# A change to a kernel

A Trainium2 kernel in Tile. Each change is traced through the code before it is run; then its result is given, and at the end why.

## The inputs

From the reference program:

~~~python
D_MODEL = 1024
BATCH = 1
SEQ = 1024
DEPTH = 2
GRID_W = 64
CTX_LEN = 256
N_MIXERS = 2
D_FF = 4 * D_MODEL
N_MOD = 6
NORM_EPS = 1e-6
MLA_HEADS = 8
MLA_NOPE = 128
MLA_ROPE = 64
MLA_V = 128
MLA_Q_RANK = 384
MLA_KV_RANK = 256
ROPE_BASE = 10000.0
Q_BLOCK = 128
GLA_HEADS = 4
GLA_DK = D_MODEL // 2 // GLA_HEADS
GLA_DV = D_MODEL // GLA_HEADS
GLA_GATE_RANK = 16
GLA_TAU = 16.0
GLA_CHUNK = 64
kernel_name = 'hybrid_mla_gla_diffusion_trunk'
_drawn_inputs = setup_inputs
def setup_inputs(seed: int = 0) -> dict:
    key = jax.random.key(seed)
    ks = jax.random.split(key, 32)
    D = D_MODEL
    n_a = (DEPTH + N_MIXERS - 1) // N_MIXERS
    n_b = DEPTH // N_MIXERS
    def nrm(k, shape, scale):
        return jax.random.normal(k, shape, jnp.float32) * scale
    return {
        'x': nrm(ks[0], (BATCH, SEQ, D), 1.0),
        'c': nrm(ks[1], (BATCH, D), 1.0),
        'ctx': nrm(ks[2], (BATCH, CTX_LEN, D), 1.0),
        'c_ctx': nrm(ks[3], (D,), 1.0),
        'ada_w': nrm(ks[4], (DEPTH, D, N_MOD * D), 0.5 * D ** -0.5),
        'ada_b': nrm(ks[5], (DEPTH, N_MOD * D), 0.02),
        'norm_g': 1.0 + nrm(ks[6], (DEPTH, 4, D), 0.02),
        'mlp_w1': nrm(ks[7], (DEPTH, D, D_FF), D ** -0.5),
        'mlp_w2': nrm(ks[8], (DEPTH, D_FF, D), D_FF ** -0.5),
        'mla_w_dq': nrm(ks[9], (n_a, D, MLA_Q_RANK), D ** -0.5),
        'mla_g_q': 1.0 + nrm(ks[10], (n_a, MLA_Q_RANK), 0.02),
        'mla_w_uq': nrm(ks[11], (n_a, MLA_Q_RANK, MLA_HEADS * (MLA_NOPE + MLA_ROPE)), MLA_Q_RANK ** -0.5),
        'mla_w_dkv': nrm(ks[12], (n_a, D, MLA_KV_RANK + MLA_ROPE), D ** -0.5),
        'mla_g_kv': 1.0 + nrm(ks[13], (n_a, MLA_KV_RANK), 0.02),
        'mla_w_ukv': nrm(ks[14], (n_a, MLA_KV_RANK, MLA_HEADS * (MLA_NOPE + MLA_V)), MLA_KV_RANK ** -0.5),
        'mla_w_o': nrm(ks[15], (n_a, MLA_HEADS * MLA_V, D), (MLA_HEADS * MLA_V) ** -0.5),
        'gla_w_q': nrm(ks[16], (n_b, D, GLA_HEADS * GLA_DK), D ** -0.5),
        'gla_w_k': nrm(ks[17], (n_b, D, GLA_HEADS * GLA_DK), D ** -0.5),
        'gla_w_v': nrm(ks[18], (n_b, D, GLA_HEADS * GLA_DV), D ** -0.5),
        'gla_w_r': nrm(ks[19], (n_b, D, GLA_HEADS * GLA_DV), D ** -0.5),
        'gla_w_gate1': nrm(ks[20], (n_b, 2, D, GLA_GATE_RANK), D ** -0.5),
        'gla_w_gate2': nrm(ks[21], (n_b, 2, GLA_GATE_RANK, GLA_HEADS * GLA_DK), GLA_GATE_RANK ** -0.5),
        'gla_b_gate': nrm(ks[22], (n_b, 2, GLA_HEADS * GLA_DK), 0.1),
        'gla_g_o': 1.0 + nrm(ks[23], (n_b, GLA_DV), 0.02),
        'gla_w_o': nrm(ks[24], (n_b, GLA_HEADS * GLA_DV, D), (GLA_HEADS * GLA_DV) ** -0.5),
    }
def setup_inputs(seed=0):
    import zlib
    import numpy as np
    out = dict(_drawn_inputs(seed))
    spreads = {}
    factors = {'norm_g': 2.887, 'mla_g_q': 8.0, 'mla_g_kv': 6.382, 'gla_b_gate': 3.213, 'gla_g_o': 8.0}
    for name, (base, spread) in spreads.items():
        noise = np.random.default_rng([zlib.crc32(name.encode()), seed]).standard_normal(out[name].shape)
        drawn = base * np.exp(spread * noise) if base else spread * noise
        out[name] = jnp.asarray(drawn.astype(out[name].dtype))
    for name, factor in factors.items():
        out[name] = (out[name] * factor).astype(out[name].dtype)
    return out
~~~

## The kernel

This version passes the check below. Parts that the changes do not touch are left out, as marked.

~~~python
from contextlib import ExitStack
from itertools import chain
import numpy as np
import concourse.bass as bass
import concourse.tile as tile
from concourse import mybir
from concourse.masks import make_identity
F32 = mybir.dt.float32
F32R = mybir.dt.float32r
U8 = mybir.dt.uint8
AF = mybir.ActivationFunctionType
ALU = mybir.AluOpType
AX = mybir.AxisListType
PSUM = bass.MemoryType.PSUM
DRAM = bass.MemoryType.DRAM
P = 128
D = 1024
KT = D // P
CTX = 256
SEQ = 1024
T = CTX + SEQ
NT = T // P
FF = 4096
FT = FF // P
NP = FT // 2
EPS = 1e-6
GRID_W = 64
HEADS = 8
QR = 384
KVR = 256
GH = 4
BLK_ORDER = (1, 0, 2)
BLK = ((0, 256), (256, 512), (768, 512))
LAT_ORDER = (2, 3, 4, 5, 0, 1, 6, 7)
VEC_ADA, VEC_G, VEC_GQ, VEC_GKV, VEC_GO, NVEC = 0, 96, 160, 163, 165, 167
SHUF = list(range(16, 32)) + list(range(0, 16))
EXP_LN_SET = 6
FILL = (3, 3, 3, 2, 2, 2, 2, 2, 1, 2, 1, 2, 1, 1, 0, 0, 0, 4, 4, 4, 4)
def bits(ap):
    return ap.bitcast(F32)
class Trunk:
    def __init__(self, ctx, tc, I, out, stop=None):
        self.tc, self.nc, self.I, self.out = tc, tc.nc, I, out
        self.n = 0
        nc = self.nc
        self.const = ctx.enter_context(tc.tile_pool(name="const", bufs=1))
        self.dram = ctx.enter_context(tc.tile_pool(name="dram", bufs=1, space=DRAM))
        self.psp = ctx.enter_context(tc.tile_pool(name="psp", bufs=8, space=PSUM))
        def const(name, shape, dt=F32):
            return self.const.tile(shape, dt, name=name)
        self.vec = const("vec", [P, NVEC])
        nc.sync.dma_start(self.vec, I["vec"])
        self.ident = const("ident", [P, P])
        make_identity(nc, self.ident)
        self.ones = const("ones", [P, P])
        nc.vector.memset(self.ones, 1.0)
        self.eps = const("eps", [P, 1])
        nc.vector.memset(self.eps, EPS)
        self.vec1 = const("vec1", [P, 96])
        nc.vector.tensor_scalar(out=self.vec1, in0=self.vec[:, 0:96], scalar1=1.0, scalar2=None, op0=ALU.add)
        self.coef = {}
        for l in range(2):
            for s in range(2):
                for m in range(6):
                    if l == 1 and s == 1 and m > 1:
                        continue
                    self.coef[l, s, m] = const(f"m{l}{s}{m}", [P, KT])
        def dram(name, shape):
            return self.dram.tile(shape, F32, name=name)
        self.x_scr = dram("x_scr", [KT, P, T])
        self.o_scr = dram("o_scr", [HEADS, P, T])
        self.hid_scr = [dram(f"hid{l}", [NP, 7, P, 512]) for l in range(2)]
        self.hidc_scr = dram("hidc", [FT, P, CTX])
        self.v_scr = dram("v_scr", [NT, P, D])
        self.r_scr = dram("r_scr", [8, P, KT, P])
        self.g_scr = dram("g_scr", [2, NT, P, 512])
        self.q_scr = dram("q_scr", [8, P, GH, P])
        self.k_scr = dram("k_scr", [NT, P, GH, P])
        self.c_scr = dram("c_scr", [P, D])
        self.a_scr = dram("a_scr", [2, 8, P, 512])
# ... lines 81 to 83 left out
        with tc.tile_pool(name="pa", bufs=1) as pa:
# ... lines 85 to 88 left out
        with tc.tile_pool(name="pb", bufs=1) as pb:
            self.pool = pb
            self.bufs = {"m": 56, "c": 16, "w": 14, "stg": 8, "s": 4, "t": 9, "y": 24}
            self.after_attention(stop)
    def exp_ln_tables(self):
        ins = self.nc.scalar.add_instruction(mybir.InstLoadActFuncSet(
            name=self.nc.get_next_instruction_name(), act_func_set_id=EXP_LN_SET, ins=[], outs=[],
            engine=mybir.EngineType.Activation))
        self.tc.keep_in_program_order(ins)
    def slot(self, tag, w, dt=F32):
        self.n += 1
        full = {"c": 256, "y": 8, "ada": D}.get(tag, 512)
        x = self.pool.tile([P, full], dt, name=f"{tag}{self.n}", tag=tag, bufs=self.bufs[tag])
        return x[:, :w]
    def m(self, w=512, dt=F32):
        return self.slot("m" if w > 256 or self.bufs["c"] == 1 else "c", w, dt)
    def t(self, w=512, dt=F32):
        return self.slot("t", w, dt)
    def tiny(self, w):
        return self.slot("y", w)
    def ps(self, w=512):
        self.n += 1
        return self.psp.tile([P, 512], F32, name=f"ps{self.n}", tag="ps")[:, :w]
    def sub(self, eng, out, a, hi):
        eng.tensor_tensor(out=out, in0=a, in1=bits(hi), op=ALU.subtract)
    def split(self, src, hi, lo, eng=None):
        self.nc.scalar.copy(hi, src)
        self.sub(eng or self.nc.gpsimd, lo, src, hi)
    def msplit(self, src, w=512, eng=None):
        hi, lo = self.m(w, F32R), self.m(w, F32R)
        self.split(src, hi, lo, eng)
        return hi, lo
    def load(self, src, tag="stg"):
        x = self.slot(tag, src.shape[-1])
        ins = self.nc.sync.dma_start(x, src)
        if tag in ("m", "s"):
            self.tc.keep_in_program_order(ins)
        return x
    def wsplit(self, src, eng=None):
        w = src.shape[-1]
        hi, lo = self.slot("w", w, F32R), self.slot("w", w, F32R)
        self.split(src, hi, lo, eng)
        return hi, lo
    def weight(self, src, eng=None):
        return self.wsplit(self.load(src), eng)
    def alternate(self):
        self.turn ^= 1
        return self.nc.gpsimd if self.turn else self.nc.vector
    def mm3(self, ps, lhs, rhs, first, last):
        mm = self.nc.tensor.matmul
        mm(ps, lhs[0], rhs[0], start=first, stop=False)
        mm(ps, lhs[0], rhs[1], start=False, stop=False)
        mm(ps, lhs[1], rhs[0], start=False, stop=last)
    @staticmethod
    def cols(x, a, n=P):
        return tuple(y[:, a:a + n] for y in x)
    def ada(self, l, s, m, k, pool=False, pinned=False):
        nc = self.nc
        pin = self.tc.keep_in_program_order if pinned else (lambda x: x)
# ... lines 148 to 157 left out
    def ada_halves(self, n):
        nc = self.nc
        for _ in range(n):
# ... lines 161 to 170 left out
            self.ada_fix(l, 0, m, k)
    def ada_fix(self, l, s, m, k):
        nc = self.nc
        c = self.co(l, s, m, k)
        o = l * 48 + m * KT + k
        if m in (0, 3):
            nc.vector.tensor_tensor(out=c, in0=c, in1=self.vec[:, o:o + 1], op=ALU.add)
            return
        which = {1: 0, 2: 1, 4: 2, 5: 3}[m]
        bias = self.vec1 if m in (1, 4) else self.vec
        go = VEC_G + (l * 4 + which) * KT + k
        nc.vector.scalar_tensor_tensor(out=c, in0=c, scalar=bias[:, o:o + 1], in1=self.vec[:, go:go + 1],
                                       op0=ALU.add, op1=ALU.mult)
    def ada_some(self, todo, n, **how):
        while n > 0 and todo:
            self.ada(*todo.pop(0), **how)
            n -= 1
    def co(self, l, s, m, k):
        return self.coef[l, s, m][:, k:k + 1]
    def sumsq(self, acc, src, first, w, eng=None):
        nc = self.nc
        if first:
            nc.scalar.activation(acc, src, AF.Square)
        else:
            sq = self.t(w)
            nc.scalar.activation(sq, src, AF.Square)
            (eng or nc.vector).tensor_tensor(out=acc, in0=acc, in1=sq, op=ALU.add)
    def rstd(self, acc, w, n):
        nc = self.nc
        tot = self.ps(w)
        nc.tensor.matmul(tot, self.ones, acc, start=True, stop=True)
        v, r = acc, self.m(w)
        nc.scalar.activation(v, tot, AF.Identity, bias=self.eps, scale=1.0 / n)
        nc.scalar.activation(r, v, AF.Ln)
        nc.scalar.activation(r, r, AF.Exp, scale=-0.5)
        nc.vector.scalar_tensor_tensor(out=v, in0=v, scalar=-0.5, in1=r, op0=ALU.mult, op1=ALU.mult)
        nc.vector.tensor_tensor(out=v, in0=v, in1=r, op=ALU.mult)
        nc.vector.scalar_tensor_tensor(out=r, in0=v, scalar=1.5, in1=r, op0=ALU.add, op1=ALU.mult)
        return r
    def modulate(self, src, rs, A, B, w):
        nc = self.nc
        u = self.t(w)
        nc.vector.scalar_tensor_tensor(out=u, in0=src, scalar=A, in1=rs, op0=ALU.mult, op1=ALU.mult)
        hi, lo = self.m(w, F32R), self.m(w, F32R)
        nc.scalar.activation(hi, u, AF.Identity, bias=B)
        nc.vector.scalar_tensor_tensor(out=lo, in0=u, scalar=B, in1=bits(hi), op0=ALU.add, op1=ALU.subtract)
        return hi, lo
    def mla(self, pa):
        nc, I, tc = self.nc, self.I, self.tc
        self.keep = pa
        self.bufs = {"k512": 24, "k256": 12}
        self.cq, self.ckv, self.kr = {}, {}, {}
        with tc.tile_pool(name="p1", bufs=1) as p1:
            self.pool = p1
            self.bufs.update({"m": 36, "c": 1, "w": 12, "stg": 4, "t": 7, "ada": 3, "y": 1})
            self.load_silu()
            self.low_rank_inputs()
        with tc.tile_pool(name="p2", bufs=1) as p2:
            self.pool = p2
            self.bufs.update({"m": 44, "c": 14, "w": 6, "stg": 2, "t": 4, "ada": 2, "y": 24})
            self.load_silu()
            self.ada_near = [(0, s, m, k) for m in (2, 3, 4) for s in (0, 1) for k in range(KT)]
            self.ada_far = [(l, 1, m, k) for l, m in ((0, 5), (1, 1), (1, 0)) for k in range(KT)]
            self.ada_late = [(l, m, k) for l, m in ((0, 5), (1, 1), (1, 0), (1, 2), (1, 3), (1, 4), (1, 5)) for k in range(KT)]
            self.heads()
    def load_silu(self):
        self.cs = self.pool.tile([P, 2, D], F32, name="cs")
    def silu(self, i):
        self.nc.sync.dma_start(self.cs[:, i], self.I["cb"][:, i])
        self.nc.scalar.activation(self.cs[:, i], self.cs[:, i], AF.Silu)
    def kept(self, w):
        self.n += 1
        return self.keep.tile([P, w], F32R, name=f"k{self.n}", tag=f"k{w}", bufs=self.bufs[f"k{w}"])
    def ksplit(self, src, w, eng=None):
        hi, lo = self.kept(w), self.kept(w)
        self.split(src, hi, lo, eng)
        return hi, lo
    def low_rank_inputs(self):
        nc, I = self.nc, self.I
        gq = [self.vec[:, VEC_GQ + i:VEC_GQ + i + 1] for i in range(3)]
        gkv = [self.vec[:, VEC_GKV + i:VEC_GKV + i + 1] for i in range(2)]
        xs, rs, raws = {}, {}, {}
        junk = self.pool.tile([P, D], F32, name="junk")
        def load_x(b):
            t0, w = BLK[b]
            xs[b] = []
            for k in range(KT):
                x = self.m(w)
                nc.sync.dma_start(x, I["xT"][k, :, t0:t0 + w])
                xs[b].append(x)
        def stats(b):
            w = BLK[b][1]
            acc = self.m(w)
            for k in range(KT):
                self.sumsq(acc, xs[b][k], k == 0, w, nc.gpsimd if b == 0 else nc.vector)
            rs[b] = self.rstd(acc, w, D)
        def lowrank(ps, gs, n, w):
            acc = self.m(w)
            for i, p in enumerate(ps):
                self.sumsq(acc, p, i == 0, w)
            r = self.rstd(acc, w, n)
            res = []
            for p, g in zip(ps, gs):
                nc.vector.scalar_tensor_tensor(out=p, in0=p, scalar=g, in1=r, op0=ALU.mult, op1=ALU.mult)
                res.append(self.ksplit(p, w))
            return res
        def ada_both(k):
            for m in (1, 0):
                w = self.slot("ada", D)
                nc.sync.dma_start(w, I["adaT"][0, m * KT + k])
                nc.vector.tensor_tensor_reduce(out=junk, in0=w, in1=self.cs[:, 0], scale=1.0, scalar=0.0,
                                               op0=ALU.mult, op1=ALU.add, accum_out=self.co(0, 0, m, k))
                self.ada_fix(0, 0, m, k)
                if m == 0:
                    nc.gpsimd.tensor_tensor(out=w, in0=w, in1=self.cs[:, 1], op=ALU.mult)
                    nc.scalar.activation(w, w, AF.Copy, accum_out=self.co(0, 1, m, k))
                else:
                    nc.vector.tensor_tensor_reduce(out=w, in0=w, in1=self.cs[:, 1], scale=1.0, scalar=0.0,
                                                   op0=ALU.mult, op1=ALU.add, accum_out=self.co(0, 1, m, k))
                self.ada_fix(0, 1, m, k)
        def kv_part(b):
            w = BLK[b][1]
            self.ckv[b] = lowrank(raws[b][3:5], gkv, KVR, w)
            self.kr[b] = self.ksplit(self.rope(raws[b][5], b, w), w)
        def q_part(b):
            self.cq[b] = lowrank(raws[b][0:3], gq, QR, BLK[b][1])
        def block(b, also):
            w = BLK[b][1]
            s = 1 if b == 0 else 0
            pss = [self.ps(w) for _ in range(6)]
            for k in range(KT):
                if b == 1:
                    ada_both(k)
                ww = [self.weight(I["wd"][k, :, i * 384:i * 384 + 384]) for i in range(2)]
                h = self.modulate(xs[b][k], rs[b], self.co(0, s, 1, k), self.co(0, s, 0, k), w)
                for n in range(6):
                    self.mm3(pss[n], self.cols(ww[n // 3], (n % 3) * P), h, k == 0, k == KT - 1)
                for f, args in also.get(k, ()):
                    f(*args)
            raws[b] = []
            for i, p in enumerate(pss):
                raw = self.m(w)
                nc.scalar.copy(raw, p)
                raws[b].append(raw)
        self.silu(0)
        load_x(1)
        self.silu(1)
        self.exp_ln_tables()
        stats(1)
        block(1, {4: [(load_x, (2,))], 6: [(stats, (2,))]})
        block(2, {1: [(load_x, (0,)), (kv_part, (1,))], 3: [(stats, (0,))], 4: [(q_part, (1,))]})
        block(0, {1: [(kv_part, (2,))], 4: [(q_part, (2,))]})
        kv_part(0)
        q_part(0)
    def rope(self, raw, b, w):
        nc, I = self.nc, self.I
        if b == 0:
            return raw
        c = slice(BLK[b][0] - CTX, BLK[b][0] - CTX + w)
        cos, sin = self.load(I["cos"][:, c], "t"), self.load(I["sin"][:, c], "t")
        sh = self.t(w)
        nc.vector.stream_shuffle(out=sh, in_=raw, mask=SHUF)
        nc.vector.tensor_tensor(out=raw, in0=raw, in1=cos, op=ALU.mult)
        nc.gpsimd.tensor_tensor(out=sh, in0=sh, in1=sin, op=ALU.mult)
        nc.vector.tensor_tensor(out=raw, in0=raw, in1=sh, op=ALU.add)
        return raw
    def evac(self, ps, w, scale=None):
        hi, lo = self.m(w, F32R), self.m(w, F32R)
        if scale is None:
            self.nc.scalar.copy(hi, ps)
            self.sub(self.nc.vector, lo, ps, hi)
        else:
            self.nc.scalar.mul(hi, ps, scale)
            self.nc.vector.scalar_tensor_tensor(out=lo, in0=ps, scalar=scale, in1=bits(hi), op0=ALU.mult,
                                                op1=ALU.subtract)
        return hi, lo
    def head_items(self, h):
        nc, I = self.nc, self.I
        scale = 192.0 ** -0.5
        st = self.st[h] = {"k": {}, "q": {}, "qr": {}}
        wk = self.weight(I["wk"][h])
        for b in (1, 2, 0):
            ps = self.ps(BLK[b][1])
            for k in range(2):
                self.mm3(ps, self.cols(wk, k * P), self.ckv[b][k], k == 0, k == 1)
            st["k"][b] = self.evac(ps, BLK[b][1])
            yield
        if h % 2 == 0:
            self.pair_r = {}
            wr = self.weight(I["wr"][h // 2])
        wq = self.weight(I["wq"][h])
        for b in (1, 2, 0):
            w = BLK[b][1]
            if h % 2 == 0:
                ps = self.ps(w)
                for k in range(3):
                    self.mm3(ps, self.cols(wr, k * P), self.cq[b][k], k == 0, k == 2)
                y = self.m(w)
                nc.scalar.mul(y, ps, scale)
                y = self.rope(y, b, w)
                qa, qb = self.m(w, F32R), self.m(w, F32R)
                nc.scalar.copy(qa[0:64], y[0:64])
                self.sub(nc.vector, qa[64:128], y[0:64], qa[0:64])
                nc.scalar.copy(qb[64:128], y[64:128])
                self.sub(nc.vector, qb[0:64], y[64:128], qb[64:128])
                self.pair_r[b] = (qa, qb)
                yield
            st["qr"][b] = self.pair_r[b][h % 2]
            ps = self.ps(w)
            for k in range(3):
                self.mm3(ps, self.cols(wq, k * P), self.cq[b][k], k == 0, k == 2)
            st["q"][b] = self.evac(ps, w, scale)
            yield
    def v_items(self, p):
        wv = self.weight(self.I["wv"][p])
        self.vs = []
        for j in range(0, NT, 2):
            ps = self.ps()
            for i in range(2):
                b = 0 if j < 2 else 1 if j < 6 else 2
                o = (j + i) * P - BLK[b][0]
                for k in range(2):
                    self.mm3(ps[:, i * 256:i * 256 + 256], self.cols(self.ckv[b][k], o), self.cols(wv, k * 256, 256),
                             k == 0, k == 1)
            self.vs.append(self.evac(ps, 512))
            yield
    def heads(self):
        self.st = {}
        for i in range(2):
            self.silu(i)
        for i in range(2):
            self.nc.sync.dma_start(self.c_scr[:, i * 512:i * 512 + 512], self.cs[:, 0, i * 512:i * 512 + 512])
        self.exp_ln_tables()
        for _ in self.head_items(0):
            pass
        for _ in self.v_items(0):
            pass
        prev = None
        for h in range(HEADS):
            nxt = self.head_items(h + 1) if h + 1 < HEADS else iter(())
            for ci, c in enumerate(((1, 0), (1, 256), (2, 0), (2, 256), (0, 0))):
                pt = self.scores(self.st[h], c)
                if prev:
                    self.attend(*prev)
                    prev = None
                if ci == 0 and h % 2 == 0 and h:
                    for _ in self.v_items(h // 2):
                        pass
                for _ in range(2 if ci < 4 else 9):
                    next(nxt, None)
                self.ada_some(self.ada_near, 1 + (ci & 1), pinned=True)
                self.ada_some(self.ada_far, 1, pool=True, pinned=True)
                prev = (h, self.vs, self.transposes(pt, c), c)
        self.attend(*prev)
        self.ada_some(self.ada_near, 1000)
        self.ada_some(self.ada_far, 1000, pool=True)
    def scores(self, st, c):
        nc = self.nc
        qb, o = c
# ... lines 430 to 432 left out
        qr = st["qr"][qb]
        last = self.ps()
        res = []
# ... lines 436 to 466 left out
    def transposes(self, p, c):
        nc = self.nc
        res = []
# ... lines 470 to 482 left out
        return res
    def attend(self, h, vs, pt, c):
        ps = self.ps(256)
        n = 2 * len(pt)
        for j in range(n):
            v = self.cols(vs[j // 2], (j % 2) * 256 + (h % 2) * P)
            self.mm3(ps, v, self.cols(pt[j // 2], (j % 2) * 256, 256), j == 0, j == n - 1)
        y = self.t(256)
        self.nc.scalar.copy(y, ps)
        t0 = BLK[c[0]][0] + c[1]
        self.nc.sync.dma_start(self.o_scr[h, :, t0:t0 + 256], y)
    def after_attention(self, stop):
        I = self.I
        self.bg, self.credit = [], 0.0
        self.cl = self.pool.tile([P, D], F32, name="cl")
# ... lines 498 to 509 left out
    def tick(self, us):
        self.credit = min(self.credit + us, 30.0) if self.bg else 0.0
        while self.bg and self.credit > 0:
            us = next(self.bg[0], None)
            if us is None:
                self.bg.pop(0)
            else:
                self.credit -= us
    def drain(self, done=lambda: False):
        while self.bg and not done():
            if next(self.bg[0], None) is None:
                self.bg.pop(0)
    def out_proj(self, *a):
        res = []
        self.run(self.out_items(res, *a))
        return res
    def out_items(self, res, l, b, wname, src, off, xsrc):
        t0, w = BLK[b]
        o = [self.msplit(self.load(src[k, :, t0 - off:t0 - off + w]), w, self.alternate()) for k in range(KT)]
        ys = []
        acc = self.m(512)[:, :w]
# ... lines 531 to 544 left out
    def residual_norm(self, *a):
        res = []
        self.bg.append(self.residual_norm_steps(res, *a))
        return res
    def residual_norm_steps(self, res, l, b, ys, acc, xsrc, gate, A=None, B=None, whole=False):
        nc = self.nc
        t0, w = BLK[b]
        s = 1 if b == 0 else 0
        xs = [self.load(xsrc[k, :, t0:t0 + w], "s") for k in range(4)]
# ... lines 554 to 584 left out
    def tt(self, eng, out, a, b, op):
        eng.tensor_tensor(out=out, in0=a, in1=b, op=op)
    def mlp(self, l, h):
# ... lines 588 to 602 left out
        C = {}
# ... lines 604 to 606 left out
        res = {}
        for g in range(NP // 4):
            self.down_group(l, g, C, yc)
        res[2] = self.end_norm(l, 2, [C[q, n] for q in ("12", "22") for n in range(4)], nxt)
        self.down_tail(l, C, yc)
        res[1] = self.end_norm(l, 1, [C[q, n] for q in ("11", "21") for n in range(4)], nxt)
# ... lines 613 to 615 left out
    def end_norm(self, l, b, ys, nxt):
        w = BLK[b][1]
        acc = self.m(512)[:, :w]
        for k in range(KT):
            self.sumsq(acc, ys[k], k == 0, w)
        return self.residual_norm(l, b, ys, acc, self.x_scr, 5, *nxt)
    def sq_relu(self, ps, w):
        r = self.t(w)
        self.nc.scalar.activation(r, ps, AF.Relu)
        self.nc.vector.scalar_tensor_tensor(out=r, in0=ps, scalar=0.0, in1=r, op0=ALU.max, op1=ALU.mult)
        return r
    def up_ctx_part(self, f, ws, hc):
        ps = self.ps(CTX)
        for k in range(KT):
            self.mm3(ps, self.cols(ws[k // 4], (k % 4) * P), hc[k], k == 0, k == KT - 1)
        self.nc.sync.dma_start(self.hidc_scr[f], self.sq_relu(ps, CTX))
    def strassen_x(self, x):
        V = self.nc.vector
        return {"11": [self.msplit(x[k], 512, V) for k in range(4)],
                "21": [self.msplit(x[k], 512, V) for k in range(4, 8)]}
    def strassen_y(self, ops, x, y):
        V, Pl, S = self.nc.vector, self.nc.gpsimd, ALU.subtract
        ops.update({n: [] for n in ("T1", "T2", "T3", "T4", "22")})
        for k in range(4):
            t1, t2, t3, t4 = (self.t() for _ in range(4))
            self.tt(Pl, t1, y[k], x[k], S)
            self.tt(V, t2, y[k + 4], t1, S)
            self.tt(Pl, t3, y[k + 4], y[k], S)
            self.tt(Pl, t4, x[k + 4], t2, S)
            for n, t in (("22", y[k + 4]), ("T2", t2), ("T1", t1), ("T3", t3), ("T4", t4)):
                ops[n].append(self.msplit(t, 512, V))
    def product(self, A, B):
        ps = self.ps()
        for k in range(4):
            self.mm3(ps, self.cols(A, k * P), B[k], k == 0, k == 3)
        return ps
    def square_relu(self, c):
        self.nc.scalar.activation(c, c, AF.Relu)
        self.nc.scalar.activation(c, c, AF.Square)
    def top_left(self, w, B):
        a, c = self.t(), self.t()
        self.nc.scalar.copy(a, self.product(w["11"], B["11"]))
        self.tt(self.nc.vector, c, self.product(w["12"], B["21"]), a, ALU.add)
        return a, c
    def up_early(self, l, p, B, hc):
        V = self.nc.vector
        w = {n: self.weight(self.I["w1"][l, 2 * p, i], V) for i, n in enumerate(("11", "12"))}
        a, c11 = self.top_left(w, B)
        self.nc.sync.dma_start(self.a_scr[l, p], a)
        self.square_relu(c11)
        self.nc.sync.dma_start(self.hid_scr[l][p, 0], c11)
        if hc:
            self.up_ctx_part(2 * p, (w["11"], w["12"]), hc)
            self.up_ctx_part(2 * p + 1, [self.weight(self.I["w1"][l, 2 * p + 1, i], V) for i in range(2)], hc)
    def up_pair(self, l, p, B, hc, early):
        nc, I = self.nc, self.I
# ... lines 672 to 694 left out
        ps = self.product(w["S2"], B["T2"])
# ... lines 696 to 698 left out
        ps = self.product(w["S3"], B["T3"])
        self.tt(V, c21, ps, c12, ALU.add)
        ps = self.product(w["S1"], B["T1"])
        self.tt(V, c22, ps, c21, ALU.add)
        self.tt(V, c12, ps, c12, ALU.add)
        ps = self.product(w["S4"], B["22"])
# ... lines 705 to 707 left out
        ps = self.product(w["22"], B["T4"])
# ... lines 709 to 712 left out
        def put(i, x):
            nc.sync.dma_start(out[i], x)
# ... lines 715 to 726 left out
        put(6, t4)
    def w2(self, l, f, i, tag="stg"):
        return self.load(self.I["mlp_w2"][l, f * P:(f + 1) * P, i * 512:i * 512 + 512], tag)
    def wsplits(self, xs):
        return [self.wsplit(x, self.alternate()) for x in xs]
    def hidden(self, l, g, i):
        return [self.msplit(self.load(self.hid_scr[l][p, i]), 512, self.nc.vector) for p in range(4 * g, 4 * g + 4)]
    def hidden_ctx(self, fs):
        return [self.msplit(self.load(self.hidc_scr[f]), CTX, self.nc.vector) for f in fs]
    def ctx_part(self, yc, W, n0, hc):
        for n in range(4):
            ps = self.ps(CTX)
            for i in range(4):
                self.mm3(ps, self.cols(W[i], n * P), hc[i], i == 0, i == 3)
            self.into_ctx(yc, n0 + n, ps)
    def down_group(self, l, g, C, yc):
        nc = self.nc
        V, Pl = nc.vector, nc.gpsimd
        add, subtract = ALU.add, ALU.subtract
        f1 = [8 * g + 2 * i for i in range(4)]
        f2 = [f + 1 for f in f1]
        def phase(A, i, *into):
            B = self.hidden(l, g, i)
            for n in range(4):
                ps = self.ps()
                for j in range(4):
                    self.mm3(ps, self.cols(A[j], n * P), B[j], j == 0, j == 3)
                for q, op in into:
                    if (q, n) in C:
                        self.tt(V, C[q, n], C[q, n], ps, op)
                    else:
                        C[q, n] = self.m()
                        nc.scalar.mul(C[q, n], ps, 1.0 if op == add else -1.0)
# ... lines 760 to 788 left out
    def down_tail(self, l, C, yc):
        add = ALU.add
        for i, q in ((0, "11"), (1, "21")):
            pss = [self.ps() for _ in range(4)]
            for g in range(NP // 4):
                f2 = [8 * g + 2 * j + 1 for j in range(4)]
                w = self.wsplits([self.w2(l, f, i) for f in f2])
                B = self.hidden(l, g, 5 + i)
# ... lines 797 to 806 left out
    def into_ctx(self, yc, n, ps):
        if n in yc:
            self.tt(self.nc.vector, yc[n], yc[n], ps, ALU.add)
        else:
            yc[n] = self.ymem[n // 2][:, (n % 2) * CTX:(n % 2) * CTX + CTX]
            self.nc.scalar.copy(yc[n], ps)
    def gla(self, h):
        nc, I = self.nc, self.I
# ... lines 815 to 826 left out
    def ready(self, x):
        self.drain(lambda: len(x) == KT)
    @staticmethod
    def run(items):
        for _ in items:
            pass
    def gate_weights(self):
        nc, I = self.nc, self.I
        self.gs, tails = [], []
        for d in range(2):
            g2 = self.load(I["gate2"][:, d])
            gs, tail = self.m(512, F32R), self.m(512, F32R)
            nc.scalar.copy(gs, g2)
            nc.vector.tensor_tensor(out=gs[64:96], in0=g2[64:96], in1=bits(gs[64:96]), op=ALU.subtract)
            nc.vector.tensor_tensor(out=tail[96:128], in0=g2[96:128], in1=bits(gs[96:128]), op=ALU.subtract)
            nc.gpsimd.dma_start(gs[97:98], tail[97:98])
            self.gs.append(gs)
    def gate_items(self, h, b):
        nc = self.nc
        t0, w = BLK[b]
        wg = [self.weight(self.I["gate1"][i]) for i in range(2)]
        ps = self.ps(w)
        for k in range(KT):
            self.mm3(ps, self.cols(wg[k // 4], (k % 4) * P), h[k], k == 0, k == KT - 1)
        st = self.m(512, F32R)[:, :w]
# ... lines 852 to 866 left out
    def proj(self, name, n, h, w):
        ws = [self.weight(self.I[name][n, i], self.alternate()) for i in range(2)]
        self.tick(w * 0.01)
        ps = self.ps(w)
        for k in range(KT):
            self.mm3(ps, self.cols(ws[k // 4], (k % 4) * P), h[k], k == 0, k == KT - 1)
        return ps
    def by_token_tile(self, scr, j0, n, y):
        m = y.shape[-1] // P
        self.nc.sync.dma_start(scr[j0:j0 + m, :, n].rearrange("j p t -> p j t"), self.g4(y))
    def head_proj(self, h, b):
        t0, w = BLK[b]
        for n in range(GH):
            y = self.t(w)
            self.nc.scalar.copy(y, self.proj("gla_wk", n, h, w))
            self.by_token_tile(self.k_scr, t0 // P, n, y)
            yield
            if b:
                y = self.t(w)
                self.nc.scalar.mul(y, self.proj("gla_wq", n, h, w), float(P) ** -0.5)
                self.by_token_tile(self.q_scr, (b - 1) * 4, n, y)
                yield
    def swish_items(self, h, b):
        nc = self.nc
        for n in range(KT):
            ps = self.proj("gla_wr", n, h, 512)
            e = self.t()
            nc.scalar.activation(e, ps, AF.Exp, scale=-1.0)
            nc.scalar.activation(e, e, AF.Ln, bias=1.0)
            nc.scalar.activation(e, e, AF.Exp, scale=-1.0)
            self.tt(nc.vector, e, ps, e, ALU.mult)
            self.by_token_tile(self.r_scr, (b - 1) * 4, n, e)
            yield
    def value_items(self, h, b, m):
        t0, w = BLK[b]
# ... lines 902 to 918 left out
    def g4(self, x):
        return x.rearrange("p (h t) -> p h t", t=P)
    def scan(self, fill):
        nc, I = self.nc, self.I
# ... lines 923 to 939 left out
        st = {}
        outs, z1 = [], []
        seen = set()
        def front(i):
            if i < len(steps):
                s, d, j = steps[i]
                st[i] = self.scan_front(d, j, s, cm[:, d * 130:d * 130 + 130])
        def scores(i):
            if i < len(steps):
                s, d, j = steps[i]
                self.scan_scores(st[i], d, j, s, mask[:, d * 512:d * 512 + 512], am[d])
# ... lines 951 to 973 left out
    def scan_front(self, d, j, s, cm):
# ... lines 975 to 983 left out
        ex = self.pool.tile([P, GH, 2], F32, name=f"ex{self.n}", tag="y", bufs=self.bufs["y"])
# ... lines 985 to 1000 left out
        st = {"ex": ex, "kt": kt}
# ... lines 1002 to 1082 left out
        nc.scalar.activation(r, r, AF.Exp, scale=-0.5)
# ... lines 1084 to 1103 left out
def rope_tables():
    half = 32
    inv = (np.float32(10000.0) ** (-np.arange(0, half, 2, dtype=np.float32) / np.float32(half))).astype(np.float32)
    pos = np.concatenate([np.arange(P) + P * t for t in LAT_ORDER])
    row = (pos // GRID_W).astype(np.float32)
    col = (pos % GRID_W).astype(np.float32)
    ar = (row[:, None] * inv).astype(np.float32)
    ac = (col[:, None] * inv).astype(np.float32)
    cr, sr, cc, sc = (f(a).astype(np.float32).T for a in (ar, ac) for f in (np.cos, np.sin))
    cos = np.concatenate([cr, cr, cc, cc], 0)
    sin = np.concatenate([-sr, sr, -sc, sc], 0)
    return np.concatenate([cos, cos], 0), np.concatenate([sin, sin], 0)
# ... lines 1116 to 1128 left out
def layout(i):
    f = np.ascontiguousarray
    A = {}
# ... lines 1132 to 1141 left out
    wq = i["mla_w_uq"][0].reshape(3, P, HEADS, 192)
    A["wq"] = f(wq[..., :P].transpose(2, 1, 0, 3).reshape(HEADS, P, 3 * P))
    A["wr"] = f(wq[..., P:].reshape(3, P, 4, P).transpose(2, 1, 0, 3).reshape(4, P, 3 * P))
    wk = i["mla_w_ukv"][0].reshape(2, P, HEADS, 2, P)
# ... lines 1146 to 1152 left out
        A[n] = f(i[src][0].reshape(2, 4, P, -1, P).transpose(3, 0, 2, 1, 4).reshape(-1, 2, P, 512))
# ... lines 1154 to 1167 left out
def build(nc, A, dbg=None, stop=None):
    I = {n: nc.dram_tensor(f"in_{n}", a.shape, mybir.dt.from_np(a.dtype), kind="ExternalInput").ap()
         for n, a in A.items()}
    out = nc.dram_tensor("out_0", (KT, P, SEQ), F32, kind="ExternalOutput").ap()
    with tile.TileContext(nc, schedule_with_timeline_sim=True) as tc, ExitStack() as ctx:
        Trunk(ctx, tc, I, out, stop)
def kernel(**inputs):
    import concourse.bacc as bacc
    from concourse.bass_utils import run_bass_kernel_spmd
    A = layout({n: np.asarray(a) for n, a in inputs.items()})
    nc = bacc.Bacc("TRN2", target_bir_lowering=False, num_devices=1)
    build(nc, A)
    r = run_bass_kernel_spmd(nc, [{f"in_{n}": a for n, a in A.items()}], core_ids=[0])
    o = r.results[0]["out_0"].reshape(D, 8, P)
    out = np.empty((8, P, D), np.float32)
    out[list(LAT_ORDER)] = o.transpose(1, 2, 0)
    return out.reshape(1, SEQ, D)
~~~

## The check

Each version is built for the chip and then run in the instruction-level simulator with its race detector on. The run must end, and the outputs must be finite and agree with the reference within bounds. A version can fail by a data race, a semaphore race, a deadlock, NaN or inf, wrong values, a read of memory that it has not written, or a refusal by the build. The simulator fills memory that was never written with NaN and refuses most reads of bytes that still belong to an earlier tile. Tile gives a tile its slot at its first write; tiles of one tag take their slots in the order in which the code first writes them, while other ready work may be reordered; a deadlock over slots is found when the kernel is built. The race detector takes semaphore waits and drains, with what follows from them, as order. Queue order serves between TensorE's matmuls and transposes, except in the row-tile case below; on another engine it does not order a compute instruction's write after an earlier compute instruction's read, whatever the distance. It also counts as data races, when nothing orders them, two engines on one PSUM bank and 32-partition quadrant, reads included; two matmuls from different row tiles of one tiling mode into one bank and quadrant; and two Pool instructions in which different Q7 cores both read or both write the same 16 partitions, the cores being counted from each operand's start partition. A wait on an engine's compute instruction covers its earlier compute instructions. Most reads of SBUF or PSUM bytes last written under another tensor's name are refused, padding included.

## Change 1, to the kernel above

~~~diff
--- before.py
+++ after.py
@@ -62,9 +62,12 @@
         for l in range(2):
             for s in range(2):
                 for m in range(6):
-                    if l == 1 and s == 1 and m > 1:
+                    if (l, m) == (0, 0) or l == 1 and s == 1 and m > 1:
                         continue
                     self.coef[l, s, m] = const(f"m{l}{s}{m}", [P, KT])
+        self.shift0 = const("shift0", [P, KT, 2])
+        for s in range(2):
+            self.coef[0, s, 0] = self.shift0[:, :, s]
         def dram(name, shape):
             return self.dram.tile(shape, F32, name=name)
         self.x_scr = dram("x_scr", [KT, P, T])
@@ -216,31 +219,24 @@
         nc.vector.scalar_tensor_tensor(out=lo, in0=u, scalar=B, in1=bits(hi), op0=ALU.add, op1=ALU.subtract)
         return hi, lo
     def mla(self, pa):
-        nc, I, tc = self.nc, self.I, self.tc
         self.keep = pa
-        self.bufs = {"k512": 24, "k256": 12}
-        self.cq, self.ckv, self.kr = {}, {}, {}
-        with tc.tile_pool(name="p1", bufs=1) as p1:
+        self.bufs = {"k512": 24, "k256": 12, "m": 38, "c": 14, "w": 8, "stg": 3, "t": 5, "ada": 3, "y": 24}
+        with self.tc.tile_pool(name="p1", bufs=1) as p1:
             self.pool = p1
-            self.bufs.update({"m": 36, "c": 1, "w": 12, "stg": 4, "t": 7, "ada": 3, "y": 1})
-            self.load_silu()
+            self.cs = p1.tile([P, 2, D], F32, name="cs")
+            self.cq, self.ckv, self.kr, self.st = {}, {}, {}, {}
             self.low_rank_inputs()
-        with tc.tile_pool(name="p2", bufs=1) as p2:
-            self.pool = p2
-            self.bufs.update({"m": 44, "c": 14, "w": 6, "stg": 2, "t": 4, "ada": 2, "y": 24})
-            self.load_silu()
             self.ada_near = [(0, s, m, k) for m in (2, 3, 4) for s in (0, 1) for k in range(KT)]
             self.ada_far = [(l, 1, m, k) for l, m in ((0, 5), (1, 1), (1, 0)) for k in range(KT)]
-            self.ada_late = [(l, m, k) for l, m in ((0, 5), (1, 1), (1, 0), (1, 2), (1, 3), (1, 4), (1, 5)) for k in range(KT)]
+            self.ada_late = [(l, m, k) for l, m in ((0, 5), (1, 1), (1, 0), (1, 2), (1, 3), (1, 4), (1, 5))
+                             for k in range(KT)]
             self.heads()
-    def load_silu(self):
-        self.cs = self.pool.tile([P, 2, D], F32, name="cs")
     def silu(self, i):
         self.nc.sync.dma_start(self.cs[:, i], self.I["cb"][:, i])
         self.nc.scalar.activation(self.cs[:, i], self.cs[:, i], AF.Silu)
-    def kept(self, w):
+    def kept(self, w, dt=F32R):
         self.n += 1
-        return self.keep.tile([P, w], F32R, name=f"k{self.n}", tag=f"k{w}", bufs=self.bufs[f"k{w}"])
+        return self.keep.tile([P, w], dt, name=f"k{self.n}", tag=f"k{w}", bufs=self.bufs[f"k{w}"])
     def ksplit(self, src, w, eng=None):
         hi, lo = self.kept(w), self.kept(w)
         self.split(src, hi, lo, eng)
@@ -249,21 +245,60 @@
         nc, I = self.nc, self.I
         gq = [self.vec[:, VEC_GQ + i:VEC_GQ + i + 1] for i in range(3)]
         gkv = [self.vec[:, VEC_GKV + i:VEC_GKV + i + 1] for i in range(2)]
-        xs, rs, raws = {}, {}, {}
-        junk = self.pool.tile([P, D], F32, name="junk")
-        def load_x(b):
+        acc, rs, raws = {}, {}, {}
+        pinned = self.tc.keep_in_program_order
+        wb = self.const.tile([P, 6, 2], F32, name="wb")
+        def x_part(b, k):
             t0, w = BLK[b]
-            xs[b] = []
-            for k in range(KT):
-                x = self.m(w)
-                nc.sync.dma_start(x, I["xT"][k, :, t0:t0 + w])
-                xs[b].append(x)
+            x = self.kept(w, F32)
+            pinned(nc.sync.dma_start(x, I["xT"][k, :, t0:t0 + w]))
+            if k == 0:
+                acc[b] = self.m(w)
+            res = self.msplit(x, w)
+            self.sumsq(acc[b], x, k == 0, w)
+            return res
         def stats(b):
-            w = BLK[b][1]
-            acc = self.m(w)
-            for k in range(KT):
-                self.sumsq(acc, xs[b][k], k == 0, w, nc.gpsimd if b == 0 else nc.vector)
-            rs[b] = self.rstd(acc, w, D)
+            rs[b] = self.rstd(acc[b], BLK[b][1], D)
+        def ada_lat_ctx(m, k):
+            w, u = self.slot("ada", D), self.slot("ada", D)
+            pinned(nc.sync.dma_start(w, I["adaT"][0, m * KT + k]))
+            nc.vector.tensor_tensor_reduce(out=u, in0=w, in1=self.cs[:, 0], scale=1.0, scalar=0.0,
+                                           op0=ALU.mult, op1=ALU.add, accum_out=self.co(0, 0, m, k))
+            self.ada_fix(0, 0, m, k)
+            if k % 2:
+                nc.vector.tensor_tensor_reduce(out=w, in0=w, in1=self.cs[:, 1], scale=1.0, scalar=0.0,
+                                               op0=ALU.mult, op1=ALU.add, accum_out=self.co(0, 1, m, k))
+            else:
+                nc.gpsimd.tensor_tensor(out=w, in0=w, in1=self.cs[:, 1], op=ALU.mult)
+                nc.scalar.activation(w, w, AF.Copy, accum_out=self.co(0, 1, m, k))
+            self.ada_fix(0, 1, m, k)
+        def weights(k, new):
+            res = []
+            for i, n in enumerate((512, 256)):
+                w = new()[:, :n]
+                pinned(nc.sync.dma_start(w, I["wd"][k, :, i * 512:i * 512 + n]))
+                res.append(w)
+            return res
+        def scaled(ws, s, k, new):
+            A = self.co(0, s, 1, k)
+            hi, lo, rest = (new() for _ in range(3))
+            for w, h, l in zip(ws, (hi, rest[:, 0:256]), (lo, rest[:, 256:512])):
+                nc.scalar.mul(h, w, A)
+                nc.vector.scalar_tensor_tensor(out=l, in0=w, scalar=A, in1=bits(h), op0=ALU.mult, op1=ALU.subtract)
+            whole = [(hi[:, n * P:n * P + P], lo[:, n * P:n * P + P]) for n in range(4)]
+            return whole + [(rest[:, n * P:n * P + P], rest[:, 256 + n * P:256 + n * P + P]) for n in range(2)]
+        def again(k):
+            ps = self.ps(12)
+            ws = weights(k, lambda: self.kept(512, F32))
+            for n in range(6):
+                nc.tensor.matmul(ps[:, 2 * n:2 * n + 2], ws[n // 4][:, n % 4 * P:n % 4 * P + P], self.shift0[:, k],
+                                 start=True, stop=True)
+            ctx_held[k] = scaled(ws, 1, k, lambda: self.m(512, F32R) if k < 6 else self.slot("w", 512, F32R))
+            flat = wb.rearrange("p n s -> p (n s)")
+            if k == 0:
+                nc.vector.tensor_copy(flat, ps)
+            else:
+                nc.vector.tensor_tensor(out=flat, in0=flat, in1=ps, op=ALU.add)
         def lowrank(ps, gs, n, w):
             acc = self.m(w)
             for i, p in enumerate(ps):
@@ -274,54 +309,62 @@
                 nc.vector.scalar_tensor_tensor(out=p, in0=p, scalar=g, in1=r, op0=ALU.mult, op1=ALU.mult)
                 res.append(self.ksplit(p, w))
             return res
-        def ada_both(k):
-            for m in (1, 0):
-                w = self.slot("ada", D)
-                nc.sync.dma_start(w, I["adaT"][0, m * KT + k])
-                nc.vector.tensor_tensor_reduce(out=junk, in0=w, in1=self.cs[:, 0], scale=1.0, scalar=0.0,
-                                               op0=ALU.mult, op1=ALU.add, accum_out=self.co(0, 0, m, k))
-                self.ada_fix(0, 0, m, k)
-                if m == 0:
-                    nc.gpsimd.tensor_tensor(out=w, in0=w, in1=self.cs[:, 1], op=ALU.mult)
-                    nc.scalar.activation(w, w, AF.Copy, accum_out=self.co(0, 1, m, k))
-                else:
-                    nc.vector.tensor_tensor_reduce(out=w, in0=w, in1=self.cs[:, 1], scale=1.0, scalar=0.0,
-                                                   op0=ALU.mult, op1=ALU.add, accum_out=self.co(0, 1, m, k))
-                self.ada_fix(0, 1, m, k)
+        def shifted(b, ns):
+            s = 1 if b == 0 else 0
+            for n in ns:
+                nc.vector.tensor_tensor(out=raws[b][n], in0=raws[b][n], in1=rs[b], op=ALU.mult)
+                nc.scalar.activation(raws[b][n], raws[b][n], AF.Identity, bias=wb[:, n, s:s + 1])
         def kv_part(b):
             w = BLK[b][1]
+            shifted(b, (3, 4, 5))
             self.ckv[b] = lowrank(raws[b][3:5], gkv, KVR, w)
             self.kr[b] = self.ksplit(self.rope(raws[b][5], b, w), w)
         def q_part(b):
+            shifted(b, (0, 1, 2))
             self.cq[b] = lowrank(raws[b][0:3], gq, QR, BLK[b][1])
-        def block(b, also):
+        def block(b, weights, also):
             w = BLK[b][1]
-            s = 1 if b == 0 else 0
             pss = [self.ps(w) for _ in range(6)]
             for k in range(KT):
-                if b == 1:
-                    ada_both(k)
-                ww = [self.weight(I["wd"][k, :, i * 384:i * 384 + 384]) for i in range(2)]
-                h = self.modulate(xs[b][k], rs[b], self.co(0, s, 1, k), self.co(0, s, 0, k), w)
+                ww = weights(k)
+                x = x_part(b, k)
                 for n in range(6):
-                    self.mm3(pss[n], self.cols(ww[n // 3], (n % 3) * P), h, k == 0, k == KT - 1)
-                for f, args in also.get(k, ()):
+                    self.mm3(pss[n], ww[n], x, k == 0, k == KT - 1)
+                for f, *args in also.get(k, ()):
                     f(*args)
-            raws[b] = []
-            for i, p in enumerate(pss):
-                raw = self.m(w)
-                nc.scalar.copy(raw, p)
-                raws[b].append(raw)
+            raws[b] = [self.m(w) for _ in range(6)]
+            for n in range(6):
+                if n % 2:
+                    nc.scalar.copy(raws[b][n], pss[n])
+                else:
+                    nc.vector.tensor_copy(raws[b][n], pss[n])
+        held, ctx_held = {}, {}
+        def first(k):
+            ada_lat_ctx(1, k)
+            held[k] = scaled(weights(k, lambda: self.slot("stg", 512)), 0, k, lambda: self.m(512, F32R))
+            return held[k]
         self.silu(0)
-        load_x(1)
         self.silu(1)
         self.exp_ln_tables()
-        stats(1)
-        block(1, {4: [(load_x, (2,))], 6: [(stats, (2,))]})
-        block(2, {1: [(load_x, (0,)), (kv_part, (1,))], 3: [(stats, (0,))], 4: [(q_part, (1,))]})
-        block(0, {1: [(kv_part, (2,))], 4: [(q_part, (2,))]})
+        block(1, first, {})
+        also = {k: [(again, 2 * k - 6), (again, 2 * k - 5)] for k in range(3, 7)}
+        also[0] = [(stats, 1)]
+        for k in range(KT):
+            also.setdefault(k, []).insert(0, (ada_lat_ctx, 0, k))
+        block(2, held.pop, also)
+        block(0, ctx_held.pop, {0: [(stats, 2)], 2: [(kv_part, 1)], 4: [(q_part, 1)], 6: [(kv_part, 2)]})
+        stats(0)
+        it = self.head_items(0)
+        self.run_some(it, 2)
+        q_part(2)
         kv_part(0)
         q_part(0)
+        for _ in it:
+            pass
+    @staticmethod
+    def run_some(it, n):
+        for _ in range(n):
+            next(it, None)
     def rope(self, raw, b, w):
         nc, I = self.nc, self.I
         if b == 0:
@@ -395,14 +438,8 @@
             self.vs.append(self.evac(ps, 512))
             yield
     def heads(self):
-        self.st = {}
-        for i in range(2):
-            self.silu(i)
         for i in range(2):
             self.nc.sync.dma_start(self.c_scr[:, i * 512:i * 512 + 512], self.cs[:, 0, i * 512:i * 512 + 512])
-        self.exp_ln_tables()
-        for _ in self.head_items(0):
-            pass
         for _ in self.v_items(0):
             pass
         prev = None
~~~

### Trace

1. The diff in order.
 - `__init__`: `(0,0)` coefficients become strided views of a new const tile `shift0` `[P, KT, 2]`.
 - `mla`: one pool `p1` replaces `p1`/`p2`; new counts are m 38, c 14, w 8, stg 3, t 5, ada 3, y 24; the second SiLU and its tile go.
 - `kept`: takes a dtype.
 - `low_rank_inputs`: x and some weights go to `k512`/`k256`; new `ada_lat_ctx`, `weights`, `scaled`, `again`; new const tile `wb` `[P, 6, 2]`.
 - `shifted`, `block`: the projection uses raw x, with weights scaled by A; rstd and the shift come afterwards.
 - Schedule: block 1 with `first`, block 2 with `held.pop`, block 0 with `ctx_held.pop`; head 0 starts early.
 - `heads`: its reload of `cs` and its head 0 loop are removed.

2. Does the space still fit? Bytes per partition in new `p1`: m 77824, c 14336, w 16384, stg 6144, t 10240, ada 12288, y 768, cs 8192, total 146176. Old `p2`: m 90112, c 14336, w 12288, stg 4096, t 8192, ada 8192, y 768, cs 8192, also 146176. Const loses two 32-byte tiles and gains `shift0` (64) and `wb` (48, padded to 64), so it grows by 64. The printed total is 146176 + 61440 for `pa` + about 2816 const = 210432, against about 208 KiB. About 2.5 KB remains, apart from any tile on unprinted lines.

3. Do m slots run out in block 1 or 2? Block 1 holds acc 1 and `held` growing by 3 per k to 24, plus 2 for each x split; at the end six raws join. At block 2, k=0: acc1, 24 held, 6 raws, acc2, 2 splits and r1 make 35 of 38. Each later trip frees 3 held. `again` at k=3 adds 6 m, and so on through k=5, giving 18; at k=7 there are 18 + 6 raws + r1 + acc2 = 26 plus splits. Block 2's raws bring this to 32 and `stats(2)` adds one. Block 0 uses c tiles for the splits of x and frees 3 m per k through k=5. These counts stay below 38.

4. Other tags. The six w tiles from `again(6)` and `again(7)` fit in 8, and `head_items(0)` takes two more for `wk`. `ada` takes two of three per call. Permanent `k512` tiles are 12 each for b=1 and b=2, which is 24; x and `again` weights are earlier temporaries with last readers inside their own blocks. `k256` has 12 permanents in 12 slots after temporaries. No circular claim on slots appears here.

5. PSUM. Each block holds 6 banks; `stats`, `again` or `lowrank` takes one more at a time, and two `again` tiles reach 8 at most. In `again`, each of six matmuls has `start=True` in one bank. By the Trainium skill's PSUM page, first_mm clears bits and not data, and none of the six accumulates later, so columns already written survive. Legal widths: N=2, output 12 fp32, one bank.

6. Shapes. `n // 4` is 0 for n=0..3 and 1 for n=4,5, matching loads of 512 and 256 columns; `n % 4 * P` stays within them. `scaled` returns four pairs from `hi`/`lo` and two from `rest`, whose halves are both written. Operands of `scalar_tensor_tensor` are all SBUF. The add in `again` has one PSUM input, which VectorE permits.

7. Who writes `co(0, s, 1, k)` before `scaled`? `first(k)` calls `ada_lat_ctx(1, k)` in block 1 for k=0..7, both s. Its `scaled(..., 0, k, ...)` follows that call, and `scaled(ws, 1, k, ...)` runs in block 2. Written in time for all eight columns.

8. Who writes `shift0[:, k]` before `again(k)`? The only printed writers are `accum_out=self.co(0, 0, 0, k)`, `accum_out=self.co(0, 1, 0, k)` and the following `ada_fix`, reached through `ada_lat_ctx(0, k)`. The schedule has
 `also = {k: [(again, 2 * k - 6), (again, 2 * k - 5)] for k in range(3, 7)}`
 and `also.setdefault(k, []).insert(0, (ada_lat_ctx, 0, k))`.
 Each block-2 trip therefore writes column k first.
 - k=0: ada(0), stats(1). 
 - k=3: ada(3), then again(0), again(1); columns 0 to 3 exist.
 - k=4: ada(4), then again(2), again(3); in time.
 - k=5: ada(5), then again(4), again(5); column 5 was written just before.
 - k=6: ada(6), then again(6), again(7). Column 7 has not been written.
 - k=7: ada(7), too late.

9. Could anything else fill column 7 earlier? `ada_near` has m 2, 3, 4 and `ada_far`/`ada_late` (0,5) or layer 1, and all of these are built after `low_rank_inputs`. `const("shift0", ...)` has no memset. `block(1, first, {})` calls only `ada_lat_ctx(1, k)`. In `again(7)`, `self.shift0[:, k]` is the matmul's moving operand, `[P, 2]`, covering both streams' column 7. Dependencies follow the traced order, so the read precedes the write and the later write waits for the read; reordering cannot heal it. The bytes are unwritten fresh SBUF, filled with NaN, from which `wb` would become NaN in all six entries, then all `raws` by `bias=wb[:, n, s:s + 1]`.

10. Remaining order. `head_items(0)` takes two steps: b=1 and b=2, whose `ckv` come from `kv_part(1)` and `kv_part(2)`; `ckv[0]` and all `cq` precede the rest. `self.st` is now set in `mla`. `cs` survives in the single pool, so dropping the second `silu` removes no source and the tile dependency still orders the `c_scr` copies. The m count in the head loop falls from 44 to 38; printed uses give about 8 + 4 + 8 + 4 + 10 = 34 plus short-lived y. `scores` and `transposes` are partly left out, so their share is not settled.

11. Weighing: the read of `shift0[:, 7]` by `again(7)` is certain on every schedule. NaN is its consequence, and the cause met first is a read of never-written memory. A slot deadlock in the head loop would come earlier, at build, but nothing printed shows one. The forecast is a failure by the unwritten read.

Verdict before the run: it reads memory that it has not written, or goes out of bounds (chance of passing: 3 in 100).

### Result

The version read memory that it had not written, or went out of bounds.

~~~text
RuntimeError: Attempt to read data for sbuf tensor shift0_94 (id: 29) accessed memory that's uninitialized
~~~

## Trying a fix

Steps 8 and 9 found this fault: `shift0_94` in the message is the tile `shift0`, and `again(7)` reads its unwritten column 7. The repair must put every `again(k)` after `ada_lat_ctx(0, k)`; starting the pairs one trip later does so without moving a producer.

~~~diff
--- before.py
+++ after.py
@@ -348,5 +348,5 @@
         self.exp_ln_tables()
         block(1, first, {})
-        also = {k: [(again, 2 * k - 6), (again, 2 * k - 5)] for k in range(3, 7)}
+        also = {k: [(again, 2 * k - 8), (again, 2 * k - 7)] for k in range(4, 8)}
         also[0] = [(stats, 1)]
         for k in range(KT):
~~~

Trips 4 to 7 now read columns 0-1, 2-3, 4-5 and 6-7, each already written. Holding context weights later lowers `m` pressure inside block 2; its end still has 18 of them, and PSUM still needs at most eight banks. All of `wb` and `ctx_held` is ready before block 0. The failing version reached the run, so its slots could be placed. What remains is a fault hidden behind the stop at the unwritten read, or a changed order near the block boundary. Chance of passing: 86 in 100.

The patched version passed the check.

The patched version passed, though it was not run on a chip. The patch cures the fault: every pair of `again` calls now follows the writes of its two columns. All of the change stays; what is given up is one trip of lead, since `again(6)` and `again(7)` now fall in block 2's last trip, directly before block 0. Calling `ada_lat_ctx(0, 7)` ahead of `again(7)` in trip 6 would be another place to mend (not run).

## Why change 1 failed

The deciding rule, no read before the first write, comes from the check. Tile orders a write after a read that the code places first, so no scheduling repairs the order. Before the change, `ada_both(k)` in block 1 stood ahead of the `modulate` that used its columns in the same trip.

A chip would be harmed too (not run): it would take whatever bytes are there as the shift, and `wb` would be wrong.

The trace in hindsight. Step 8 decided it by listing the trips one by one, and step 9 then excluded an earlier writer.

One slip is in step 3: its 26 at k=7 leaves out the three tiles of `held[7]`, which that trip's matmuls still read, so the count is 29 plus splits. That is still below 38, and the step's conclusion stands.

The space sum (210432 bytes of about 208 KiB) recounts correctly from the printed tiles.

The failing version's run reached a simulated read, so the build had accepted its space and found no slot deadlock. The patched version passed as a whole, which settles the same doubts of steps 2 and 10 for the new schedule. Step 10's head-loop count covers printed uses only; the share of `scores` and `transposes` cannot be recounted here, since they are partly left out.

To carry over. When a change defers work into a per-trip schedule, list for each trip which index the producer writes and which the consumer reads, and compare them through the last trip, especially where the consumer takes two indices a trip and the producer one.
